# A change to a kernel

A Trainium2 kernel in raw Bass. Each change is traced through the code before it is run; then its result is given, and at the end why.

## The inputs

From the reference program:

~~~python
D_MODEL = 1024
BATCH = 1
SEQ = 512
DEPTH = 2
DEC_BATCH = 8
DEC_SEQ = 8
PAST_LEN = 4096
PAGE_SIZE = 128
N_MIXERS = 2
N_MLSTM = (DEPTH + 1) // 2
N_S5 = DEPTH // 2
M_HEADS = 8
QK_DIM = D_MODEL // 2
V_DIM = D_MODEL
DK = QK_DIM // M_HEADS
DV = V_DIM // M_HEADS
MLSTM_CHUNK = 64
IN_COLS = 2 * QK_DIM + 2 * V_DIM + 2 * M_HEADS
S5_GROUP = 16
S5_GROUPS = D_MODEL // S5_GROUP
S5_STATE = 64
DT_MIN = 0.001
DT_MAX = 0.1
D_FF = 4 * D_MODEL
EPS = 1e-6
kernel_name = "mlstm_s5_hybrid_decode_step"
~~~

The reference program's inputs, by name, type and shape:

~~~text
x_prompt: float32 [1, 512, 1024]
x_sample: float32 [8, 8, 1024]
state_mlstm_C: float32 [1, 8, 8, 64, 128]
state_mlstm_n: float32 [1, 8, 8, 64]
state_mlstm_m: float32 [1, 8, 8]
state_s5_re: float32 [1, 8, 64, 64]
state_s5_im: float32 [1, 8, 64, 64]
norm_mix_g: float32 [2, 1024]
norm_ffn_g: float32 [2, 1024]
norm_final_g: float32 [1024]
mlstm_w_in: float32 [1, 1024, 3088]
mlstm_b_i: float32 [1, 8]
mlstm_b_f: float32 [1, 8]
mlstm_head_norm_g: float32 [1, 1024]
mlstm_w_out: float32 [1, 1024, 1024]
s5_lambda_re: float32 [1, 64, 64]
s5_lambda_im: float32 [1, 64, 64]
s5_log_dt: float32 [1, 64]
s5_b_re: float32 [1, 64, 64, 16]
s5_b_im: float32 [1, 64, 64, 16]
s5_c_re: float32 [1, 64, 16, 64]
s5_c_im: float32 [1, 64, 16, 64]
s5_d: float32 [1, 1024]
s5_w_glu: float32 [1, 1024, 2048]
ffn_w_up: float32 [2, 1024, 4096]
ffn_w_down: float32 [2, 4096, 1024]
~~~

## The kernel

This version passes the check below. Parts that the changes do not touch are left out, as marked.

~~~python
from contextlib import ExitStack
import numpy as np
import concourse.bass as bass
from concourse import mybir
ALU = mybir.AluOpType
ACT = mybir.ActivationFunctionType
F32 = mybir.dt.float32
F32R = mybir.dt.float32r
P = 128
D = 1024
KT = D // P
B = 8
T = 8
TS = B * T
L = 512
N = TS + L
HN = N // 2
COLS = N // T
NB = L // P
# ... lines 20 to 26 left out
GC = 16
SP = 64
# ... lines 29 to 72 left out
V_MIX0, V_MIX1, V_FFN0, V_FFN1, V_FIN, V_HEAD, V_SKIP = range(7)
def build(nc, x_prompt, x_sample, st_C, st_n, st_m, st_re, st_im, g_mix, g_ffn, g_fin, w_in, b_i, b_f,
# ... lines 75 to 80 left out
    slab_in = w_in[0].rearrange("(k p) c -> p k c", p=P)
# ... lines 82 to 86 left out
    with ctx:
# ... lines 88 to 93 left out
        R = sb("R", [P, N])
        acc = sb("acc", [P, N])
        sqb = sb("sqb", [P, N])
        ident = sb("ident", [P, P])
        ones = sb("ones", [P, P])
        vec = sb("vec", [P, 7, KT])
        eps = sb("eps", [P, 1])
# ... lines 101 to 107 left out
        fin = sb("fin", [P, 8])
        A_RE, A_IM, CF_RE, CF_IM, MAG8, COS8, SIN8 = range(7)
        M0, BI, BF, DEC, MPT = 0, 9, 10, 11, 20
        with ExitStack() as early:
            xtok = sb("xtok", [P, 5, D], stack=early)
# ... lines 113 to 120 left out
        hid_hi = sb("hid_hi", [P, KT, N], F32R)
        hid_lo = sb("hid_lo", [P, KT, N], F32R)
        xg_stack = ExitStack()
        xg_hi = sb("xg_hi", [P, KT, N], F32R, stack=xg_stack)
        xg_lo = sb("xg_lo", [P, KT, N], F32R, stack=xg_stack)
        with ExitStack() as mixer:
            qkvo = sb("qkvo", [P, 25, N], stack=mixer)
# ... lines 128 to 195 left out
        with ExitStack() as s5_a:
            U2 = sb("U2", [P, G, COLS], stack=s5_a)
            with ExitStack() as un_mem:
                unat = sb("unat", [P, 6, N], stack=un_mem)
# ... lines 200 to 202 left out
        yv = [acc[:], sqb[:]] + [U2[:, 8 * k:8 * k + 8, :].rearrange("p g b -> p (g b)") for k in range(6)]
# ... lines 204 to 208 left out
            bblk = sb("bblk", [P, 2, GP, 2, GC], stack=taps_mem)
            ktap = sb("ktap", [P, KT, TAPS], stack=taps_mem)
        with ExitStack() as fin_mem:
            xf = sb("xf", [P, KT, N], stack=fin_mem)
# ... lines 213 to 218 stand in the diff
            return ap.rearrange("p (t b) -> p b t", t=T)
        def blocks(ap):
            return ap.rearrange("p (b t) -> p b t", t=T)
        pair_raw = (raw1[:], raw[:].rearrange("p s k c -> p (s k c)").rearrange("p (k c) -> p k c", c=2 * P))
# ... lines 223 to 235 left out
        def slab_ps(s):
            return ps[:, 2 * s:2 * s + 2, 0:HN]
        def sems(names):
            return [ctx.enter_context(nc.semaphore(n)) for n in names.split()]
        (x_in, x2_in, vec_in, lam_in, craw_in, nrow_in, gate_in, b_in, st5_in) = sems(
# ... lines 241 to 246 stand in the diff
            "whi_done w_ready slab_done")
        (sq_done, sq0_done, sq7_done, acc_done, xhi_done, xg_ready, stat_done, rms_done, R_ready) = sems(
            "sq_done sq0_done sq7_done acc_done xhi_done xg_ready stat_done rms_done R_ready")
        (scaled, squared, hhi_done, hid_ready) = sems(
            "scaled squared hhi_done hid_ready")
        (gate_pe, gate_act, am_ready, q4_clear, q4_ready, m_ready, dec_rhs, tk_pe, ex_ready) = sems(
            "gate_pe gate_act am_ready q4_clear q4_ready m_ready dec_rhs tk_pe ex_ready")
        (att_const, kv_done, kv_act, kv_dve, osig_act, osig_ready, us_done, us_arg, us_exp, es_ready) = sems(
            "att_const kv_done kv_act kv_dve osig_act osig_ready us_done us_arg us_exp es_ready")
        (ub_out, s_done, exp_done, p1_done, p_done, p_masked) = sems(
            "ub_out s_done exp_done p1_done p_done p_masked")
        (qblk_ready, ncol_ready, pv3_done, pv_done, ot3_act, ot_act, ot_ready, ssq_done, ms_ready, rstd_ready, htok_ready,
         ht_done, hf_ready) = sems(
            "qblk_ready ncol_ready pv3_done pv_done ot3_act ot_act ot_ready ssq_done ms_ready rstd_ready htok_ready ht_done "
            "hf_ready")
        (kws_ready, upa_done, upb_done, cb_done, c_new, n_pe, n_rows) = sems(
            "kws_ready upa_done upb_done cb_done c_new n_pe n_rows")
        (bb_done, pool_pre, taps_done, kt_act, taps_set, taps_out, h0_act) = sems(
            "bb_done pool_pre taps_done kt_act taps_set taps_out h0_act")
        (u_ready, y7_out, row_sel, r2_pe, r2_act, r2_ready, un_ready) = sems(
            "u_ready y7_out row_sel r2_pe r2_act r2_ready un_ready")
        (s5_set, gs_ready, gt_done, gt_ready, v_done, h_ready, cols_ready, hst_ready, sy_done, yev_ready) = sems(
            "s5_set gs_ready gt_done gt_ready v_done h_ready cols_ready hst_ready sy_done yev_ready")
        (ssend_pe, ssend_rows, sig_done, glu_done) = sems(
            "ssend_pe ssend_rows sig_done glu_done")
        (fin_pe, fin_act, fin_ready, xf_ready, yt_done, y_act, y_dve, y_out, out_done) = sems(
            "fin_pe fin_act fin_ready xf_ready yt_done y_act y_dve y_out out_done")
        (pair_sums, hid_sums, x_added) = sems(
            "pair_sums hid_sums x_added")
        blk_in, ub_in, raw_in, ps_free, c_in, c_out, y2_out = (
# ... lines 277 to 281 left out
        class Steps:
            def __init__(self, eng, own):
                self.eng, self.own, self.n = eng, own, 0
            def link(self, ins):
                self.n += 1
                ins.then_inc(self.own, 1)
                self.eng.wait_ge(self.own, self.n)
        def load_slab(sp, base, j, src):
            s = base % 2
            if base >= 2:
                sp.wait_ge(w_ready, split_no(base) - 2 + 2 * j)
            sp.dma_start(raw[:, s], src).then_inc(raw_in[s], 16)
        def split_hi(act, base, j):
            s = base % 2
            if base >= 2:
                act.wait_ge(slab_done, product_no(base) - 2 + 2 * j)
            act.wait_ge(raw_in[s], 16 * raw_no(base) + 16 * j)
            nc.scalar.activation(whi[:, s], raw[:, s], ACT.Copy).then_inc(whi_done, 1)
        def split_lo(dve, base, j):
            s = base % 2
            dve.wait_ge(whi_done, split_no(base) + 2 * j)
            nc.vector.tensor_tensor(wlo[:, s], raw[:, s], whi[:, s].bitcast(F32),
                                    ALU.subtract).then_inc(w_ready, 1)
        def product(pe, base, j, rhs, ready=None, ks=range(KT)):
            s = base % 2
            hi, lo = rhs
            if 0 in ks:
                pe.wait_ge(w_ready, split_no(base) + 2 * j)
                if base >= 2:
                    pe.wait_ge(ps_free[s], base // 2 + j)
            for k in ks:
                if ready:
                    pe.wait_ge(ready[0], ready[1] + k + 1)
                for n, (w, a) in enumerate(((whi, hi), (whi, lo), (wlo, hi))):
                    for c in range(2):
                        last = nc.tensor.matmul(ps[:, 2 * s + c, 0:HN], w[:, s, k, :],
                                                a[:, k, c * HN:(c + 1) * HN],
                                                start=(k == 0 and n == 0), stop=(k == KT - 1 and n == 2))
            if KT - 1 in ks:
                last.then_inc(slab_done, 1)
        def stats(pe, stage):
            pe.wait_ge(acc_done, ACC0[stage + 1])
            for c in range(2):
                last = nc.tensor.matmul(ps[:, 4 + c, 0:HN], ones[:], acc[:, c * HN:(c + 1) * HN],
                                        start=True, stop=True)
# ... lines 327 to 333 stand in the diff
            nc.vector.reciprocal(R[:], R[:]).then_inc(R_ready, 1)
            dve.wait_ge(R_ready, n + 1)
        def gain(v, k):
            return vec[:, v, k:k + 1] if isinstance(k, int) else vec[:, v, bass.ds(k, 1)]
        def tile(a, k):
# ... lines 339 to 347 stand in the diff
                base += step * q
                eng.wait_ge(ps_free[base % 2], base // 2 + 1 + step * j)
        def prep_hi(act, q, j, stage, n, v):
            wait_x(act, stage, q, j)
            k = q + 2 * j
            nc.scalar.activation(tile(xg_hi, k), tile(x, k), ACT.Identity,
                                 scale=gain(v, k)).then_inc(xhi_done, 1)
        def prep_lo(dve, k, n, v):
# ... lines 356 to 362 stand in the diff
            wait_x(pool, stage, 0)
            nc.gpsimd.tensor_tensor(acc[:], x[:, 0], x[:, 0], ALU.mult).then_inc(acc_done, 1)
            for k in range(1, ACC0[stage + 1] - n0):
                pool.wait_ge(acc_done, n0 + k)
                wait_x(pool, stage, k)
                nc.gpsimd.tensor_tensor(sqb[:], x[:, k], x[:, k], ALU.mult).then_inc(sq_done, 1)
                pool.wait_ge(sq_done, n0 - (stage - 1) + k)
                nc.gpsimd.tensor_tensor(acc[:], acc[:], sqb[:], ALU.add).then_inc(acc_done, 1)
        def last_squares(dve, stage):
            wait_x(dve, stage, KT - 1)
            nc.vector.tensor_tensor(R[:], x[:, KT - 1], x[:, KT - 1], ALU.mult).then_inc(sq7_done, 1)
# ... lines 374 to 379 left out
        FILL = {0: 16, 6: 10, 7: 10}
        OFF = [0, 512, 1024, 896]
        block = ctx.enter_context(nc.Block())
        @block.sync
# ... lines 384 to 394 stand in the diff
                                 st_n[0, 2 * b4 + b2]).then_inc(nrow_in, 16)
            with nc.allow_non_contiguous_dma(reason="80 numbers"):
                sp.dma_start(gs[:, M0:M0 + B], st_m[0].rearrange("b h -> h b")).then_inc(gate_in, 16)
                sp.dma_start(gs[:, BI:BI + 1], b_i.rearrange("a h -> h a")).then_inc(gate_in, 16)
                sp.dma_start(gs[:, BF:BF + 1], b_f.rearrange("a h -> h a")).then_inc(gate_in, 16)
            for ri, a in enumerate((c_re, c_im)):
# ... lines 401 to 403 left out
            load_slab(sp, 2, 0, slab_in[:, :, P:2 * P])
            load_slab(sp, 3, 0, slab_in[:, :, 2 * P:3 * P])
            with sp.Fori(0, 10) as j:
                for q in range(2):
                    load_slab(sp, 4 + q, j, slab_in[:, :, bass.ds((3 + q) * P + j * (2 * P), P)])
            sp.wait_ge(m_ready, 1)
            sp.dma_start(d_ub, qkvo[0:8, 24, TS:N]).then_inc(ub_out, 16)
            def load_u_row(h):
# ... lines 412 to 415 left out
                sp.dma_start(Ub[h % 2], d_ub[h:h + 1, :].to_broadcast([P, L])).then_inc(ub_in[h % 2], 16)
# ... lines 417 to 422 left out
            def load_state(h):
                s = h % 2
                if h < 2:
                    sp.wait_ge(slab_done, 25)
# ... lines 427 to 512 left out
            def s5_loads():
# ... lines 514 to 517 left out
                for hf in range(2):
                    for ri, a in enumerate((st_re, st_im)):
                        sp.dma_start(srow[:, 2 * ri + hf, :],
                                     a[0].rearrange("b (a g) p -> (b a) (g p)", g=2)[hf * P:(hf + 1) * P]).then_inc(st5_in, 16)
# ... lines 522 to 553 left out
            sp.wait_ge(slab_done, product_no(I_GLU) - 1)
# ... lines 555 to 590 left out
            for hf in range(2):
                for ri, a in enumerate((s_re, s_im)):
                    sp.dma_start(a[0].rearrange("b (a g) p -> (b a) (g p)", g=2)[hf * P:(hf + 1) * P],
                                 srow[:, 2 * ri + hf, :]).then_inc(out_done, 16)
# ... lines 595 to 611 left out
        def _(pool):
            own = Steps(pool, pool_step)
            own.link(nc.gpsimd.memset(ident[:], 0.0))
            nc.gpsimd.affine_select(out=ident[:], in_=ident[:], compare_op=ALU.not_equal, fill=1.0, base=0,
                                    pattern=[[-1, P]], channel_multiplier=1).then_inc(const_done, 1)
            nc.gpsimd.memset(ones[:], 1.0)
            nc.gpsimd.memset(gs[:, 8:9], 0.0)
            nc.gpsimd.memset(eps[:], EPS).then_inc(const_done, 1)
# ... lines 620 to 625 stand in the diff
            own.link(nc.gpsimd.memset(SEL[:], 1.0))
            nc.gpsimd.affine_select(out=SEL[:], in_=SEL[:], compare_op=ALU.is_equal, fill=0.0, base=0,
                                    pattern=[[-1, H], [0, P]], channel_multiplier=1)
            nc.gpsimd.memset(Qblk[:], 0.0)
# ... lines 630 to 636 left out
            own.link(nc.gpsimd.tensor_copy(Msk[:].rearrange("s (b t) -> s b t", b=B),
                                           MB[:].unsqueeze(2).to_broadcast([TS, B, T])))
            nc.gpsimd.affine_select(out=Msk[:], in_=Msk[:], compare_op=ALU.is_ge, fill=0.0, base=0,
                                    pattern=[[1, TS]], channel_multiplier=-1).then_inc(att_const, 1)
            pool.wait_ge(slab_done, 25)
            nc.gpsimd.memset(Vtok[:, :, :, DV:E1], 1.0).then_inc(att_const, 1)
            pool.wait_ge(osig_act, 1)
            for h in range(H):
                nc.gpsimd.tensor_scalar(qkvo[:, 16 + h], qkvo[:, 16 + h], 1.0, 0.5, ALU.add, ALU.mult).then_inc(osig_ready, 1)
# ... lines 646 to 656 left out
            def keys(h):
# ... lines 658 to 665 left out
                nc.gpsimd.tensor_tensor(Kblk[:, s], Kws[0:TS, s, 0, :].unsqueeze(1).to_broadcast([TS, B, DK]),
                                        MB[:].unsqueeze(2).to_broadcast([TS, B, DK]), ALU.mult).then_inc(kws_ready, 1)
# ... lines 668 to 674 left out
            nc.gpsimd.tensor_tensor(es, es, Msk[:].unsqueeze(1).to_broadcast([TS, H, TS]), ALU.mult).then_inc(es_ready, 1)
# ... lines 676 to 709 left out
            pool.wait_ge(slab_done, pair_product(7, 7))
# ... lines 711 to 768 left out
            pool.wait_ge(slab_done, product_no(PLAIN[1] + 7))
            own.link(nc.gpsimd.memset(bblk[:], 0.0))
            own.link(nc.gpsimd.memset(ktap[:, :, 0:PAD], 0.0))
            for g2 in range(2):
                hf = slice(g2 * SP, (g2 + 1) * SP)
# ... lines 774 to 793 left out
            a8 = [PW[:, ri, T:T + 1, :].to_broadcast([P, B, GP]) for ri in range(2)]
# ... lines 795 to 798 left out
                last = nc.gpsimd.tensor_tensor(hN[:, ri], hN[:, ri], tmp[2 + ri], ALU.add)
                if not ri:
                    own.link(last)
            last.then_inc(pool_pre, 1)
# ... lines 803 to 812 stand in the diff
        def _(act):
            own = Steps(act, act_step)
            for v, a in ((V_MIX0, g_mix), (V_FFN0, g_ffn), (V_HEAD, g_head), (V_SKIP, s5_d)):
                n = a.shape[0] * KT
                act.dma_start(vrow[v * KT:v * KT + n, :], a.rearrange("v (k p) -> (v k) p", p=P)).then_inc(vec_in, 16)
            act.dma_start(vrow[V_FIN * KT:(V_FIN + 1) * KT, :], g_fin.rearrange("(k p) -> k p", p=P)).then_inc(vec_in, 16)
# ... lines 819 to 837 stand in the diff
            split_hi(act, 4, 0)
            act.wait_ge(gate_pe, 1)
            gz = halves(gw[:, GT1, :])
            act.wait_ge(gate_in, 48)
            own.link(nc.scalar.activation(gz, ps[0:8, 6:8, 0:HN], ACT.Abs, bias=gs[:, BF:BF + 1]))
            own.link(nc.scalar.activation(gw[:, GT1, :], gw[:, GT1, :], ACT.Exp, scale=-1.0))
            nc.scalar.activation(gw[:, GT1, :], gw[:, GT1, :], ACT.Ln, bias=ones[0:8, 0:1]).then_inc(gate_act, 1)
            split_hi(act, 5, 0)
            split_hi(act, 6, 0)
            act.wait_ge(m_ready, 1)
            nc.scalar.activation(gs[:, DEC:DEC + B], gs[:, DEC:DEC + B], ACT.Exp).then_inc(gate_act, 1)
            with act.Fori(1, 9) as j:
                for q in range(2):
                    split_hi(act, 5 + q, j)
            split_hi(act, 23, 0)
            split_hi(act, 24, 0)
# ... lines 854 to 859 left out
            nc.scalar.activation(dcy[DK:P], ps[DK:P, 6, 0:64].rearrange("p (h b c) -> p h b c", h=H, c=2)[:, :, :, 1],
                                 ACT.Copy).then_inc(ex_ready, 1)
            act.wait_ge(ps_free[0], 12)
            act.wait_ge(ps_free[1], 11)
# ... lines 864 to 866 left out
            act.wait_ge(ps_free[1], 12)
            act.wait_ge(ps_free[0], 13)
            nc.scalar.activation(qkvo[:, 22:24, :], qkvo[:, 22:24, :], ACT.Tanh, scale=0.5).then_inc(osig_act, 1)
            for i in range(0, 12, 2):
                act.wait_ge(kv_done, i + 1)
                r = 2 * (i % 4)
                if i < 4:
                    nc.scalar.activation(Ktok[:, 1:5, i, :], ps[:, r, :].rearrange("p (i c) -> p i c", i=NB), ACT.Copy)
                    nc.scalar.activation(Ktok[0:TS, 0, i, :], ps[0:TS, r + 1, 0:P], ACT.Copy).then_inc(kv_act, 1)
                else:
                    nc.scalar.activation(Vtok[:, 1:5, i - 4, 0:DV], ps[:, r, :].rearrange("p (i c) -> p i c", i=NB), ACT.Copy)
                    nc.scalar.activation(Vtok[0:TS, 0, i - 4, 0:DV], ps[0:TS, r + 1, 0:P], ACT.Copy).then_inc(kv_act, 1)
# ... lines 879 to 887 left out
            def head_hi(h):
                act.wait_ge(hf_ready, h + 1)
                nc.scalar.activation(hid_hi[:, h], qkvo[:, 16 + h], ACT.Copy).then_inc(hhi_done, 1)
# ... lines 891 to 895 left out
            for h in range(H + 1):
# ... lines 897 to 905 left out
                if h < H:
# ... lines 907 to 909 left out
                    nc.scalar.activation(OT[:, 1:4, :], ps[:, 4, 0:3 * E1].rearrange("p (i c) -> p i c", i=3),
                                         ACT.Copy).then_inc(ot3_act, 1)
                    act.wait_ge(pv_done, h + 1)
                    nc.scalar.activation(OT[:, 4, :], ps[:, 5, 0:E1], ACT.Copy)
                    nc.scalar.activation(Is[:], ps[0:TS, 5, 2 * E1:3 * E1], ACT.Copy, scale=EX[0:TS, 0, 64 + h:65 + h]).then_inc(ot_act, 1)
# ... lines 915 to 918 left out
            nc.scalar.activation(TK[0:H, 1, 0:DK], ps[0:H, 7, 0:DK], ACT.Copy).then_inc(n_rows, 1)
# ... lines 920 to 923 left out
            def up_act(base, j, e):
                s = base % 2
                act.wait_ge(slab_done, product_no(base) + 2 * j)
                nc.scalar.activation(halves(rbuf[:]), slab_ps(s), ACT.Relu).then_inc(ps_free[s], 1)
                split_hi(act, base + 2, j)
                act.wait_ge(scaled, 1 + e)
                nc.scalar.activation(qbuf[:], tbuf[:], ACT.Square).then_inc(squared, 1)
                act.wait_ge(squared, 1 + e)
            def gains_out(k):
# ... lines 933 to 939 left out
                nc.scalar.activation(GT[s].rearrange("p (r q) c -> p r (q c)", r=2), ps[:, GB[k]:GB[k] + 2, :],
                                     ACT.Copy).then_inc(gt_ready, 1)
            def plain_act():
                for f in (2, 3):
                    up, down = PLAIN[f - 2], PLAIN[f - 2] + 8
                    with act.Fori(0, 4) as j:
                        for q in range(2):
                            up_act(up + q, j, 8 * f + q + 2 * j)
                            nc.scalar.activation(tile(hid_hi, q + 2 * j), qbuf[:], ACT.Copy).then_inc(hhi_done, 1)
# ... lines 949 to 957 left out
                nc.scalar.activation(h0[:].rearrange("p r b g -> p (r b g)"), ps[:, 4, :], ACT.Copy).then_inc(h0_act, 1)
                for r in range(2):
                    nc.scalar.activation(ktap[:, 4 * r:4 * r + 4, PAD:TAPS], ps[:, 6 + r, :].rearrange("p (k c) -> p k c", k=4),
                                         ACT.Copy).then_inc(kt_act, 1)
# ... lines 962 to 965 left out
            def up_hi(slab):
                e, b = behind(slab), blocks_before(slab)
                if e in (0, 1):
                    act.wait_ge(slab_done, pair_product(4 * b - 1, 7 if e else 3))
                    act.wait_ge(blk_in[0], raw1_loads(4 * b - 1, 2))
                else:
                    act.wait_ge(slab_done, product_no(slab) - 2)
                    act.wait_ge(raw_in[slab % 2], 16 * raw_no(slab))
                nc.scalar.activation(whi[:, slab % 2], up_raw(slab), ACT.Copy).then_inc(whi_done, 1)
            def a11_hi(p):
                act.wait_ge(blk_in[p % 2], pair_loads(p))
                if p:
                    act.wait_ge(slab_done, pair_product(p - 1, 1))
                nc.scalar.activation(wx_hi[:, 0], quads(p)[0], ACT.Copy).then_inc(whi_done, 1)
            def s12_hi(p):
                b, j = divmod(p, PAIRS_F)
                act.wait_ge(pair_sums, 4 * p + 3)
                act.wait_ge(slab_done, pair_product(p - 1, 3) if j else product_no(UP[b] + 6))
                nc.scalar.activation(two(whi[:, 1]), wsum[:, 0:2], ACT.Copy).then_inc(whi_done, 1)
            def s34_hi(p):
                act.wait_ge(pair_sums, 4 * p + 4)
                if p:
                    act.wait_ge(slab_done, pair_product(p - 1, 6))
                nc.scalar.activation(wx_hi[:, 1:3], wsum[:, 2:4], ACT.Copy).then_inc(whi_done, 1)
            def a2_hi(p):
                b, j = divmod(p, PAIRS_F)
                act.wait_ge(slab_done, pair_product(p - 1, 7) if j else product_no(UP[b] + 7))
                nc.scalar.activation(two(whi[:, 0]), pair_raw[p % 2][:, 4:8].rearrange("p k (m c) -> p m k c", m=2),
                                     ACT.Copy).then_inc(whi_done, 1)
            def final_tile(k):
                wait_x(act, 4, k)
                if k < 7:
# ... lines 998 to 1000 left out
                    nc.scalar.activation(sq, x[:, k], ACT.Square).then_inc(sq0_done, 1)
                nc.scalar.activation(xf[:, k], x[:, k], ACT.Identity, scale=gain(V_FIN, k)).then_inc(xf_ready, 1)
            def block_act(b):
                l, f = layer(b)
                for e in range(8):
                    slab, kk = UP[b] + e, e // 2
                    act.wait_ge(slab_done, product_no(slab))
                    nc.scalar.activation(halves(rbuf[:]), slab_ps(slab % 2), ACT.Relu).then_inc(ps_free[slab % 2], 1)
# ... lines 1009 to 1019 left out
                    if e % 2 == 0:
                        if f or kk:
                            act.wait_ge(hid_ready, hid_count(b, kk - 1, 3))
                        nc.scalar.activation(hB[:, 0:2].rearrange("p n c -> p (n c)"), tbuf[:], ACT.Square).then_inc(squared, 1)
# ... lines 1024 to 1026 left out
                        nc.scalar.activation(hB_hi[:, kk, 3], hB[:, 4], ACT.Copy).then_inc(hhi_done, 1)
                    else:
                        nc.scalar.activation(hB[:, 2:4].rearrange("p n c -> p (n c)"), tbuf[:], ACT.Square).then_inc(squared, 1)
                        act.wait_ge(squared, tile_count(b, e))
                        nc.scalar.activation(hB_hi[:, kk, 1:3], hB[:, 2:4], ACT.Copy).then_inc(hhi_done, 1)
                        act.wait_ge(hid_sums, 8 * b + 2 * kk + 2)
                        nc.scalar.activation(hB_hi[:, kk, 4:7], hB[:, 5:8], ACT.Copy).then_inc(hhi_done, 1)
# ... lines 1034 to 1053 left out
            def y_hi(k):
                act.wait_ge(yn_in[k], 16 * T + 16)
                nc.scalar.activation(blocks(hid_hi[:, k]), steps(yv[k]), ACT.Copy).then_inc(hhi_done, 1)
            act.wait_ge(r2_pe, 1)
            nc.scalar.activation(R2[:], ps[:, 6, 0:COLS], ACT.Sqrt, bias=eps[:, 0:1], scale=1.0 / D).then_inc(r2_act, 1)
            def columns(k):
# ... lines 1060 to 1066 left out
                nc.scalar.activation(Hst[:, s, :, :, 0:B], h0[:, :, :, g].rearrange("p r b g -> p r g b"),
                                     ACT.Copy).then_inc(cols_ready, 1)
# ... lines 1069 to 1098 left out
            nc.scalar.activation(prow[:], ps[0:2 * GP, 5, 0:P], ACT.Copy).then_inc(ssend_rows, 1)
            with act.Fori(0, 4) as j:
                for q in range(2):
                    base = I_GLU + 2 * q
                    split_hi(act, base + 2, 2 * j)
                    act.wait_ge(slab_done, product_no(base) + 4 * j)
                    act.wait_ge(ps_free[0], I_GLU // 2 + 1 + q + 2 * j)
                    nc.scalar.activation(halves(gbuf[:]), slab_ps(1), ACT.Tanh, scale=0.5).then_inc(ps_free[1], 1)
                    split_hi(act, base + 3, 2 * j)
                    prep_hi(act, q, j, 3, 2, V_FFN1)
# ... lines 1109 to 1113 left out
            nc.scalar.activation(fin[0:TS, 0:1], ps[0:TS, 4, 0:1], ACT.Sqrt, bias=eps[0:TS, 0:1], scale=1.0 / D)
            nc.scalar.activation(fin[:, 1:5], ps[:, 4, 2:10:2], ACT.Sqrt, bias=eps[:, 0:1], scale=1.0 / D).then_inc(fin_act, 1)
            act.wait_ge(fin_ready, 1)
            for i in range(5):
                n = TS if i == 0 else P
                act.wait_ge(yt_done, i + 1)
                nc.scalar.activation(finished[i][:, 0:512], ps[0:n, YB[i], :], ACT.Copy, scale=fin[0:n, i:i + 1]).then_inc(y_act, 1)
        @block.vector
        def _(dve):
            own = Steps(dve, dve_step)
            V = nc.vector
# ... lines 1125 to 1140 stand in the diff
            dtb = dt2[:, 1, :].unsqueeze(2).to_broadcast([GP, 2, SP])
            for r in range(2):
                last = V.tensor_tensor(lg[:, 2 + r, :].rearrange("a (b p) -> a b p", b=2),
                                       lg[:, r, :].rearrange("a (b p) -> a b p", b=2), dtb, ALU.mult)
            last.then_inc(lam_dve, 1)
            dve.wait_ge(lam_dve, 1)
            for r, shift in ((7, 0.0), (8, 0.25)):
                own.link(V.tensor_scalar(t6, lidt, 1.0 / (2 * np.pi), shift, ALU.mult, ALU.add))
                own.link(V.tensor_scalar(t6, t6, MAGIC, None, ALU.add))
                own.link(V.tensor_scalar(t6, t6, -MAGIC, None, ALU.add))
                own.link(V.scalar_tensor_tensor(lg[:, r, :], t6, -TWO_PI_HI, lidt, ALU.mult, ALU.add))
# ... lines 1152 to 1164 stand in the diff
            split_lo(dve, 4, 0)
            def pair_in(j):
                for q in range(2):
                    scale_in(3 + q, j, 2 + q + 2 * j)
                    split_lo(dve, 5 + q, j)
            dve.wait_ge(gate_pe, 1)
            dve.wait_ge(gate_in, 48)
            V.tensor_scalar(halves(gw[:, LI, :]), ps[0:8, 4:6, 0:HN], gs[:, BI:BI + 1], None, ALU.add)
            dve.wait_ge(gate_act, 1)
            own.link(V.tensor_scalar(halves(gw[:, LF, :]), ps[0:8, 6:8, 0:HN], gs[:, BF:BF + 1], 0.0, ALU.add, ALU.min))
            own.link(V.tensor_tensor(gw[:, LF, :], gw[:, LF, :], gw[:, GT1, :], ALU.subtract))
# ... lines 1176 to 1202 left out
            def c_columns(ri):
                dve.wait_ge(craw_pe, ri + 1)
                for g2 in range(2):
                    hf = slice(g2 * SP, (g2 + 1) * SP)
# ... lines 1207 to 1246 left out
            dve.wait_ge(const_done, 2)
            V.tensor_tensor(gw[:, LF, 0:64].rearrange("k (h b) -> k h b", h=H),
                            ident[0:8, 0:8].unsqueeze(2).to_broadcast([8, H, B]),
                            gs[:, DEC:DEC + B].unsqueeze(1).to_broadcast([8, H, B]), ALU.mult).then_inc(dec_rhs, 1)
# ... lines 1251 to 1305 left out
            def gated_lo(h):
                dve.wait_ge(hhi_done, h + 1)
                V.tensor_tensor(hid_lo[:, h], qkvo[:, 16 + h], hid_hi[:, h].bitcast(F32), ALU.subtract).then_inc(hid_ready, 1)
            dve.wait_ge(us_done, 1)
            V.tensor_tensor(Es.rearrange("s (h t) -> s h t", h=H), ps[0:TS, 7, :].rearrange("s (h t) -> s h t", h=H),
                            TK[0:TS, 0, 0:H].unsqueeze(2).to_broadcast([TS, H, TS]), ALU.add).then_inc(us_arg, 1)
# ... lines 1312 to 1430 left out
            def up_even(b, e):
                kk = e // 2
                dve.wait_ge(squared, tile_count(b, e))
                V.tensor_tensor(hB[:, 4], hB[:, 1], hB[:, 0], ALU.subtract).then_inc(hid_sums, 1)
                dve.wait_ge(hhi_done, hid_count(b, kk, 1))
                V.tensor_tensor(hB_lo[:, kk, 0:4:3], hB[:, 1:5:3], hB_hi[:, kk, 0:4:3].bitcast(F32), ALU.subtract).then_inc(hid_ready, 1)
            def hidden_sums(b, e):
# ... lines 1438 to 1442 left out
                V.scalar_tensor_tensor(hB[:, 7], hB[:, 5], -1.0, hB[:, 3], ALU.mult, ALU.subtract).then_inc(hid_sums, 1)
            def hidden_lo(b, e, n):
# ... lines 1445 to 1449 left out
                V.tensor_tensor(hB_lo[:, kk, t], hB[:, t.start + 1:t.stop + 1], hB_hi[:, kk, t].bitcast(F32),
                                ALU.subtract).then_inc(hid_ready, 1)
            def block_dve(b):
                l, f = layer(b)
                p = 4 * b
                for e in range(8):
# ... lines 1456 to 1459 left out
                    dve.wait_ge(ps_free[slab % 2], slab // 2 + 1)
                    V.tensor_tensor(tbuf[:], rbuf[:], R[:], ALU.mult).then_inc(scaled, 1)
# ... lines 1462 to 1531 left out
            def normalised(k):
                dve.wait_ge(u2_in[k // 2], 16)
                u = U2[:, 8 * k:8 * k + 8, :]
                V.tensor_tensor(u, u, R2P.unsqueeze(1).to_broadcast([P, 8, COLS]), ALU.mult).then_inc(un_ready, 1)
# ... lines 1536 to 1562 left out
            def y_lo(k):
                dve.wait_ge(hhi_done, HID0[1] - KT + 1 + k)
                dve.wait_ge(sy_done, 6 if k < 4 else 8)
                V.tensor_tensor(blocks(hid_lo[:, k]), steps(yv[k]), blocks(hid_hi[:, k].bitcast(F32)), ALU.subtract).then_inc(hid_ready, 1)
# ... lines 1567 to 1575 left out
            with dve.Fori(0, 4) as j:
                for q in range(2):
                    base = I_GLU + 2 * q
                    split_lo(dve, base + 2, 2 * j)
                    dve.wait_ge(ps_free[1], base // 2 + 1 + 2 * j)
# ... lines 1581 to 1583 left out
                    dve.wait_ge(slab_done, product_no(base) + 1 + 4 * j)
                    V.tensor_tensor(halves(tb2[:]), slab_ps(0), halves(sbuf[:]), ALU.mult).then_inc(glu_done, 1)
                    dve.wait_ge(glu_done, 1 + q + 2 * j)
                    k = q + 2 * j
                    V.tensor_tensor(tile(x, k), tile(x, k), tb2[:], ALU.add).then_inc(ps_free[0], 1)
# ... lines 1589 to 1593 left out
            V.reciprocal(fin[0:TS, 0:1], fin[0:TS, 0:1])
            V.reciprocal(fin[:, 1:5], fin[:, 1:5]).then_inc(fin_ready, 1)
            dve.wait_ge(fin_ready, 1)
            for i in range(5):
                n = TS if i == 0 else P
                dve.wait_ge(yt_done, i + 1)
                V.tensor_scalar(finished[i][:, 512:1024], ps[0:n, YB[i] + 1, :], fin[0:n, i:i + 1], None, ALU.mult).then_inc(y_dve, 1)
        @block.tensor
        def _(pe):
            pe.wait_ge(const_done, 1)
            def warm_up(n):
                for _ in range(n):
                    nc.tensor.transpose(ps[:, 6, 0:P], ident[:], ident[:])
# ... lines 1607 to 1646 stand in the diff
            for g in range(2):
                for c in range(2):
                    last = nc.tensor.matmul(ps[0:8, 4 + 2 * g + c, 0:HN], ident[:, GATE_ROW + 8 * g:GATE_ROW + 8 * g + 8],
                                            qkvo[:, 24, c * HN:(c + 1) * HN], start=True, stop=True)
            last.then_inc(gate_pe, 1)
            def pair_in(j):
                for q in range(2):
                    product(pe, 3 + q, j, xg)
            def c_turn(ri):
                for k in range(KT):
                    last = nc.tensor.transpose(ps[:, 6 + k // 4, k % 4 * P:(k % 4 + 1) * P],
                                               craw[:, ri, k].rearrange("p a b -> p (a b)"), ident[:])
# ... lines 1659 to 1681 left out
            nc.tensor.matmul(ps[:, 6, 0:64], ones[0:8, :], gw[:, LF, 0:64], start=True, stop=True).then_inc(tk_pe, 1)
# ... lines 1683 to 1687 left out
            pe.wait_ge(ps_free[0], 13)
            pe.wait_ge(ps_free[1], 12)
            pe.wait_ge(ex_ready, 2)
            for i in range(12):
# ... lines 1692 to 1699 left out
                nc.tensor.transpose(ps[0:TS, r + 1, 0:P], qkvo[:, 4 + i, 0:TS], ident[:]).then_inc(kv_done, 1)
# ... lines 1701 to 1725 left out
            def heads_out(h):
# ... lines 1727 to 1732 left out
                nc.tensor.transpose(ps[:, 7, 448:512], Htok[0:TS, 0, :], ident[0:TS, 0:TS]).then_inc(ht_done, 1)
# ... lines 1734 to 1801 left out
            nc.tensor.transpose(ps[0:H, 7, 0:DK], nP[:], ident[0:DK, 0:DK]).then_inc(n_pe, 1)
# ... lines 1803 to 1861 left out
            def token_sums(a):
                for c in range(0, N, 64):
                    hf, i = (0, 0) if c == 0 else ((c - TS) // 64 % 2, 1 + (c - TS) // P)
# ... lines 1865 to 1867 left out
            def block_pe(b):
# ... lines 1869 to 1885 left out
                for j in range(4):
# ... lines 1887 to 1891 left out
                    if j == 0:
# ... lines 1893 to 1895 left out
                        last.then_inc(slab_done, 1)
                    else:
                        quad_product(X, a11, B11, True).then_inc(slab_done, 1)
# ... lines 1899 to 1901 left out
                    quad_product(Z, s1, T1, True).then_inc(slab_done, 1)
                    pe.wait_ge(x_added, PRODUCTS * p + 1)
                    if j == 0:
# ... lines 1905 to 1910 left out
                        quad_product(X, s2, T2, False, (3,), True).then_inc(slab_done, 1)
                        quad_product(Y, a12, B21, False, (3,)).then_inc(slab_done, 1)
                    else:
                        quad_product(X, s2, T2, False, range(4), True).then_inc(slab_done, 1)
                        pe.wait_ge(w_ready, pair_split(p, 4))
                        quad_product(Y, a12, B21, True).then_inc(slab_done, 1)
                    pe.wait_ge(x_added, PRODUCTS * p + 3)
                    quad_product(X, s3, T3, False, range(4), True).then_inc(slab_done, 1)
                    quad_product(Z, s4, B22, False, (3,) if j == 0 else range(4), True).then_inc(slab_done, 1)
# ... lines 1920 to 1923 left out
                    quad_product(X, a22, T4, False, range(4), True).then_inc(slab_done, 1)
# ... lines 1925 to 1927 left out
            def block_sums(k):
# ... lines 1929 to 1933 left out
                for q in range(4):
                    for ri in range(2):
                        for g2 in range(2):
                            hf = slice(g2 * SP, (g2 + 1) * SP)
# ... lines 1938 to 1968 left out
            for a in (acc, R):
                if a is R:
                    pe.wait_ge(sq7_done, 1)
                for i in range(T):
                    hf, c = slice(i // 4 * 64, i // 4 * 64 + 64), (7 - i % 4) * GC
# ... lines 1974 to 1976 left out
            pe.wait_ge(ps_free[0], I_GLU // 2 + 1)
            pe.wait_ge(ps_free[1], I_GLU // 2)
# ... lines 1979 to 2001 left out
            for i in range(4):
                nc.tensor.transpose(ps[:, 4, i * P:(i + 1) * P], hN[:, i // 2].rearrange("p b g -> p (b g)")[:, i % 2 * P:(i % 2 + 1) * P], ident[:])
            nc.tensor.transpose(ps[0:2 * GP, 5, 0:P], hP[:].rearrange("p r g -> p (r g)"), ident[:]).then_inc(ssend_pe, 1)
            product(pe, I_GLU, 0, hid, y_of, (KT - 1,))
            product(pe, I_GLU + 1, 0, hid, y_of, range(5, KT))
            with pe.Fori(0, 7) as j:
                for q in range(2):
                    product(pe, I_GLU + 2 + q, j, hid)
# ... lines 2010 to 2012 left out
            def turn(i, ks):
                cols = slice(0, TS) if i == 0 else slice(TS + (i - 1) * P, TS + i * P)
                n = cols.stop - cols.start
                for k in ks:
                    pe.wait_ge(xf_ready, k + 1)
                    last = nc.tensor.transpose(ps[0:n, YB[i] + k // 4, k % 4 * P:(k % 4 + 1) * P], xf[:, k, cols], ident[:])
                return last
# ... lines 2020 to 2026 stand in the diff
            turn(0, range(6, KT)).then_inc(yt_done, 1)
            turn(1, range(KT)).then_inc(yt_done, 1)
            for i in range(2, 5):
# ... lines 2030 to 2033 left out
_INS = ['x_prompt', 'x_sample', 'state_mlstm_C', 'state_mlstm_n', 'state_mlstm_m', 'state_s5_re', 'state_s5_im',
# ... lines 2035 to 2037 left out
_OUTS = [(1, L, D), (B, T, D), (1, 1, H, DK, DV), (1, 1, H, DK), (1, 1, H), (1, 1, G, SP), (1, 1, G, SP),
# ... lines 2039 to 2053 left out
~~~

## The check

Each version is built for the chip and then run in the instruction-level simulator with its race detector on. The run must end, and the outputs must be finite and agree with the reference within bounds. A version can fail by a data race, a semaphore race, a deadlock, NaN or inf, wrong values, a read of memory that it has not written, or a refusal by the build. The simulator fills memory that was never written with NaN and refuses most reads of bytes that still belong to an earlier tile.

## Change 1, to the kernel above

~~~diff
--- before.py
+++ after.py
@@ -213,6 +213,13 @@
             ybuf = sb("ybuf", [P, NB, D], stack=fin_mem)
         finished = [ys] + [ybuf[:, i] for i in range(NB)]
         ps = ctx.enter_context(nc.psum_tensor("ps", [P, 8, 512], F32))
+        XB = (0, 2, 4, 6, 2, 4, 6, 2)
+        def turned(b):
+            return ps[:, b:b + 2, :].rearrange("p a c -> p (a c)")[:, TS:TS + N]
+        ssq = sqb[:, 128:138].rearrange("p (h i) -> p h i", h=2)
+        ssum = sqb[:, 140:145]
+        diag = acc[:, 0:L].rearrange("p (i c) -> p i c", i=NB)
+        diag0 = sqb[0:TS, 0:TS]
         def halves(ap):
             return ap.rearrange("p (n c) -> p n c", n=2)
         def steps(ap):
@@ -241,6 +248,8 @@
             "x_in x2_in vec_in lam_in craw_in nrow_in gate_in b_in st5_in")
         (dve_step, act_step, pool_step) = sems(
             "dve_step act_step pool_step")
+        (xsq_done, diag_ready, x_act) = sems(
+            "xsq_done diag_ready x_act")
         (const_done, xt_done, x_ready, vec_pe, vec_ready, lam_pe, lam_act, lam_dve, craw_pe, craw_ready) = sems(
             "const_done xt_done x_ready vec_pe vec_ready lam_pe lam_act lam_dve craw_pe craw_ready")
         (whi_done, w_ready, slab_done) = sems(
@@ -327,7 +336,7 @@
             last.then_inc(stat_done, 1)
         def rms(act, n):
             act.wait_ge(stat_done, n + 1)
-            nc.scalar.activation(halves(R[:]), ps[:, 4:6, 0:HN], ACT.Sqrt, bias=eps[:, 0:1],
+            nc.scalar.activation(halves(R[:]) if n else R[:], ps[:, 4:6, 0:HN] if n else turned(4), ACT.Sqrt, bias=eps[:, 0:1],
                                  scale=1.0 / D).then_inc(rms_done, 1)
         def inv_rms(dve, n):
             dve.wait_ge(rms_done, n + 1)
@@ -339,9 +348,7 @@
             return a[:, k] if isinstance(k, int) else a[:, bass.ds(k, 1), :].rearrange("p a n -> p (a n)")
         X_SLABS = {1: (I_OUT, 1), 2: (I_FFN[0] + 40, 1), 3: (I_GLU + 1, 2)}
         def wait_x(eng, stage, q, j=0):
-            if stage == 0:
-                eng.wait_ge(x_ready, q + 1)
-            elif stage == 4:
+            if stage == 4:
                 eng.wait_ge(x_added, PRODUCTS * (20 + q // 2) + 6 + q % 2)
             else:
                 base, step = X_SLABS[stage]
@@ -356,7 +363,6 @@
             dve.wait_ge(xhi_done, KT * n + 1 + k)
             nc.vector.scalar_tensor_tensor(tile(xg_lo, k), tile(x, k), gain(v, k), tile(xg_hi, k).bitcast(F32),
                                            ALU.mult, ALU.subtract).then_inc(xg_ready, 1)
-        sq0 = [qkvo[:, 16 + k] for k in range(KT)]
         ACC0 = (0, 0, 8, 15, 23, 28)
         def square_sums(pool, stage):
             n0 = ACC0[stage]
@@ -384,11 +390,9 @@
         def _(sp):
             for hf, arrived in enumerate((x_in, x2_in)):
                 c = slice(hf * D // 2, (hf + 1) * D // 2)
+                sp.dma_start(xtok[:, 1:5, c], x_prompt[0].rearrange("(i p) d -> p i d", p=P)[:, :, c]).then_inc(arrived, 16)
                 sp.dma_start(xtok[0:TS, 0, c], x_sample.rearrange("b t d -> (b t) d")[:, c]).then_inc(arrived, 16)
-                for i in range(NB):
-                    sp.dma_start(xtok[:, 1 + i, c], x_prompt[0, i * P:(i + 1) * P, c]).then_inc(arrived, 16)
-            load_slab(sp, 0, 0, slab_in[:, :, 24 * P + 16 - P:24 * P + 16])
-            load_slab(sp, 1, 0, slab_in[:, :, 0:P])
+                load_slab(sp, hf, 0, slab_in[:, :, 24 * P + 16 - P:24 * P + 16] if hf == 0 else slab_in[:, :, 0:P])
             for b4 in range(4):
                 for b2 in range(2):
                     sp.dma_start(nrow[b4 * 8:b4 * 8 + 8, b2 * DK:(b2 + 1) * DK],
@@ -620,6 +624,7 @@
             own.link(nc.gpsimd.memset(gw[:, AM, :], 1.0))
             nc.gpsimd.memset(gw[:, AM, 0:TS + 1:T], 0.0).then_inc(am_ready, 1)
             pool.wait_ge(xt_done, KT)
+            pool.wait_ge(xsq_done, 10)
             nc.gpsimd.memset(Q4, 0.0).then_inc(q4_clear, 1)
             pool.wait_ge(q4_clear, 1)
             pool.wait_ge(craw_ready, 3)
@@ -803,10 +808,10 @@
             pool.wait_ge(pool_pre, 1)
             square_sums(pool, 3)
             squares = hB[:].rearrange("p (s h) c -> p s (h c)", h=2)
-            pool.wait_ge(sq0_done, KT + 2)
+            pool.wait_ge(sq0_done, 2)
             nc.gpsimd.tensor_tensor(acc[:], squares[:, 0], squares[:, 1], ALU.add).then_inc(acc_done, 1)
             for k in range(2, 6):
-                pool.wait_ge(sq0_done, KT + 1 + k)
+                pool.wait_ge(sq0_done, 1 + k)
                 pool.wait_ge(acc_done, ACC0[4] + k - 1)
                 nc.gpsimd.tensor_tensor(acc[:], acc[:], squares[:, k % 4], ALU.add).then_inc(acc_done, 1)
         @block.scalar
@@ -819,19 +824,41 @@
             act.dma_start(lg[:, 0, :], lam_re[0].rearrange("(a b) p -> a (b p)", b=2)).then_inc(lam_in, 16)
             act.dma_start(lg[:, 1, :], lam_im[0].rearrange("(a b) p -> a (b p)", b=2)).then_inc(lam_in, 16)
             act.dma_start(dt2[:, 0, :], log_dt[0].rearrange("(a b) -> a b", b=2)).then_inc(lam_in, 16)
+            act.wait_ge(const_done, 2)
+            nc.scalar.activation(fin[:, 0:1], eps[:], ACT.Sqrt)
+            def token_squares(hf, i):
+                n = P if i else TS
+                nc.scalar.activation(qkvo[0:n, 14 + 5 * hf + i, 0:L], xtok[0:n, i, hf * L:(hf + 1) * L], ACT.Square,
+                                     accum_out=ssq[0:n, hf, i:i + 1]).then_inc(xsq_done, 1)
+            def turned_hi(k):
+                act.wait_ge(xt_done, k + 1)
+                nc.scalar.activation(xg_hi[:, k], turned(XB[k]), ACT.Identity, scale=gain(V_MIX0, k)).then_inc(xhi_done, 1)
+            def turned_copy(k):
+                nc.scalar.activation(x[:, k], turned(XB[k]), ACT.Copy).then_inc(x_act, 1)
+            act.wait_ge(x_in, 32)
+            token_squares(0, 0)
             act.wait_ge(vec_ready, 1)
-            for k in range(KT):
-                prep_hi(act, k, 0, 0, 0, V_MIX0)
-                nc.scalar.activation(sq0[k], x[:, k], ACT.Square).then_inc(sq0_done, 1)
-                if k in (3, 5):
-                    split_hi(act, (k - 3) // 2, 0)
+            for k in range(4):
+                turned_hi(k)
+            split_hi(act, 0, 0)
+            turned_copy(3)
+            for i in range(1, 5):
+                token_squares(0, i)
+            act.wait_ge(x2_in, 32)
+            token_squares(1, 0)
+            for k in range(4, KT):
+                turned_hi(k)
+            turned_copy(7)
+            split_hi(act, 1, 0)
+            for i in range(1, 5):
+                token_squares(1, i)
+            split_hi(act, 2, 0)
+            rms(act, 0)
             act.wait_ge(lam_in, 48)
             nc.scalar.activation(dt2[:, 1, :], dt2[:, 0, :], ACT.Exp).then_inc(lam_act, 1)
             act.wait_ge(lam_dve, 1)
             nc.scalar.activation(lg[:, 4, :], lg[:, 2, :], ACT.Exp)
             nc.scalar.activation(lg[:, 16, :], lg[:, 2, :], ACT.Exp, scale=float(T)).then_inc(lam_act, 1)
-            rms(act, 0)
-            split_hi(act, 2, 0)
             split_hi(act, 3, 0)
             act.wait_ge(lam_dve, 2)
             nc.scalar.activation(lg[:, 10:12, :], lg[:, 7:9, :], ACT.Sin).then_inc(lam_act, 1)
@@ -1125,16 +1152,37 @@
             lr, li, lrdt, lidt, mag, t6, t9, t19 = (lg[:, n, :] for n in (0, 1, 2, 3, 4, 6, 9, 19))
             dve.wait_ge(vec_pe, 1)
             V.tensor_copy(vec[:].rearrange("p v k -> p (v k)"), ps[:, 4, 0:56]).then_inc(vec_ready, 1)
-            for k in range(KT + 1):
-                if k < KT:
-                    r = 2 * (k % 2)
-                    dve.wait_ge(xt_done, k + 1)
-                    V.tensor_copy(x[:, k, TS:N], ps[:, r, :])
-                    V.tensor_copy(x[:, k, 0:TS], ps[:, r + 1, 0:TS]).then_inc(x_ready, 1)
-                if k:
-                    prep_lo(dve, k - 1, 0, V_MIX0)
-                if k in (5, KT):
-                    split_lo(dve, 0 if k == 5 else 1, 0)
+            def turned_lo(k):
+                dve.wait_ge(xhi_done, k + 1)
+                V.scalar_tensor_tensor(xg_lo[:, k], turned(XB[k]), gain(V_MIX0, k), xg_hi[:, k].bitcast(F32), ALU.mult,
+                                       ALU.subtract).then_inc(xg_ready, 1)
+            def turned_copy(k):
+                V.tensor_copy(x[:, k], turned(XB[k])).then_inc(x_ready, 1)
+            for k in range(3):
+                turned_lo(k)
+                turned_copy(k)
+            split_lo(dve, 0, 0)
+            for k in range(3, 6):
+                turned_lo(k)
+            turned_copy(4)
+            turned_lo(6)
+            turned_lo(7)
+            turned_copy(5)
+            split_lo(dve, 1, 0)
+            turned_copy(6)
+            dve.wait_ge(xsq_done, 10)
+            V.tensor_tensor(ssum[0:TS, 0:1], ssq[0:TS, 0, 0:1], ssq[0:TS, 1, 0:1], ALU.add)
+            own.link(V.tensor_tensor(ssum[:, 1:5], ssq[:, 0, 1:5], ssq[:, 1, 1:5], ALU.add))
+            V.tensor_tensor(diag0, ident[0:TS, 0:TS], ssum[0:TS, 0:1].to_broadcast([TS, TS]), ALU.mult)
+            V.tensor_tensor(diag, ident[:].unsqueeze(1).to_broadcast([P, NB, P]),
+                            ssum[:, 1:5].unsqueeze(2).to_broadcast([P, NB, P]), ALU.mult).then_inc(diag_ready, 1)
+            def scale_in(base, j, t):
+                s = base % 2
+                dve.wait_ge(slab_done, base + 1 + 2 * j)
+                V.tensor_tensor(halves(tile(qkvo, t)), slab_ps(s), halves(R[:]), ALU.mult).then_inc(ps_free[s], 1)
+            split_lo(dve, 2, 0)
+            inv_rms(dve, 0)
+            scale_in(0, 0, 24)
             dve.wait_ge(vec_pe, 2)
             V.tensor_copy(nT[:], ps[:, 7, 0:32]).then_inc(vec_ready, 1)
             dve.wait_ge(lam_act, 1)
@@ -1152,13 +1200,6 @@
                 own.link(V.scalar_tensor_tensor(lg[:, r, :], t6, -TWO_PI_LO, lg[:, r, :], ALU.mult, ALU.add))
             own.link(V.tensor_scalar(lg[:, 8, :], lg[:, 8, :], float(np.pi / 2), None, ALU.add))
             V.tensor_scalar(lg[:, 7:9, :], lg[:, 7:9, :], 3.1415925, -3.1415925, ALU.min, ALU.max).then_inc(lam_dve, 1)
-            def scale_in(base, j, t):
-                s = base % 2
-                dve.wait_ge(slab_done, base + 1 + 2 * j)
-                V.tensor_tensor(halves(tile(qkvo, t)), slab_ps(s), halves(R[:]), ALU.mult).then_inc(ps_free[s], 1)
-            inv_rms(dve, 0)
-            scale_in(0, 0, 24)
-            split_lo(dve, 2, 0)
             scale_in(1, 0, 0)
             split_lo(dve, 3, 0)
             scale_in(2, 0, 1)
@@ -1607,40 +1648,47 @@
             warm_up(20)
             pe.wait_ge(vec_in, 16 * 5)
             nc.tensor.transpose(ps[:, 4, 0:56], vrow[:], ident[0:56, 0:56]).then_inc(vec_pe, 1)
-            warm_up(20)
-            pe.wait_ge(x_in, 16 * 5)
-            def squares_sum(k):
-                if k == 0:
-                    pe.wait_ge(vec_ready, 1)
-                    pe.wait_ge(const_done, 2)
-                pe.wait_ge(sq0_done, k + 1)
-                for c in range(2):
-                    last = nc.tensor.matmul(ps[:, 4 + c, 0:HN], ones[:], sq0[k][:, c * HN:(c + 1) * HN],
-                                            start=(k == 0), stop=(k == KT - 1))
-                if k == KT - 1:
-                    last.then_inc(stat_done, 1)
-            for k in range(KT):
-                r = 2 * (k % 2)
-                if k >= 2:
-                    pe.wait_ge(x_ready, k - 1)
-                if k == 4:
-                    pe.wait_ge(x2_in, 16 * 5)
+            warm_up(8)
+            def turn_x(k):
+                t = turned(XB[k])
                 for i in range(NB):
-                    nc.tensor.transpose(ps[:, r, i * P:(i + 1) * P], xtok[:, 1 + i, k * P:(k + 1) * P], ident[:])
-                nc.tensor.transpose(ps[:, r + 1, 0:TS], xtok[0:TS, 0, k * P:(k + 1) * P],
-                                    ident[0:TS, 0:TS]).then_inc(xt_done, 1)
-                if k >= 2:
-                    squares_sum(k - 2)
+                    nc.tensor.transpose(t[:, TS + i * P:TS + (i + 1) * P], xtok[:, 1 + i, k * P:(k + 1) * P], ident[:])
+                nc.tensor.transpose(t[:, 0:TS], xtok[0:TS, 0, k * P:(k + 1) * P], ident[0:TS, 0:TS]).then_inc(xt_done, 1)
+            xg, hid = (xg_hi, xg_lo), (hid_hi, hid_lo)
+            def first_product(k):
+                product(pe, 0, 0, xg, (xg_ready, 0), (k,))
+            pe.wait_ge(x_in, 32)
+            turn_x(0)
+            turn_x(1)
+            pe.wait_ge(vec_ready, 1)
+            turn_x(2)
+            turn_x(3)
+            for _ in range(18):
+                nc.tensor.transpose(ps[:, 7, 2 * P:3 * P], ident[:], ident[:])
+            pe.wait_ge(x_ready, 1)
+            first_product(0)
+            first_product(1)
+            pe.wait_ge(x2_in, 32)
+            for k, (lo, copied, n) in enumerate(((2, x_ready, 2), (3, x_ready, 3), (4, x_act, 1), (5, x_ready, 4))):
+                pe.wait_ge(xg_ready, lo)
+                pe.wait_ge(copied, n)
+                turn_x(4 + k)
+                if k:
+                    first_product(k + 1)
+            for k in range(5, KT):
+                first_product(k)
+            pe.wait_ge(x_act, 2)
+            product(pe, 1, 0, xg, None, range(4))
+            pe.wait_ge(x_ready, 5)
+            pe.wait_ge(diag_ready, 1)
+            r = turned(4)
+            nc.tensor.matmul(r[:, 0:TS], ones[0:TS, :], diag0, start=True, stop=True)
+            nc.tensor.matmul(r[:, TS:TS + 3 * P], ones[:], acc[:, 0:3 * P], start=True, stop=True)
+            nc.tensor.matmul(r[:, TS + 3 * P:N], ones[:], acc[:, 3 * P:L], start=True, stop=True).then_inc(stat_done, 1)
+            product(pe, 1, 0, xg, None, range(4, KT))
             pe.wait_ge(nrow_in, 16 * 8)
+            pe.wait_ge(x_ready, 6)
             nc.tensor.transpose(ps[:, 7, 0:32], nrow[:], ident[0:32, 0:32]).then_inc(vec_pe, 1)
-            pe.wait_ge(x_ready, KT - 1)
-            xg, hid = (xg_hi, xg_lo), (hid_hi, hid_lo)
-            product(pe, 0, 0, xg, (xg_ready, 0), range(KT - 2))
-            for k in range(KT - 2, KT):
-                squares_sum(k)
-            product(pe, 0, 0, xg, (xg_ready, 0), range(KT - 2, KT))
-            pe.wait_ge(x_ready, KT)
-            product(pe, 1, 0, xg)
             product(pe, 2, 0, xg)
             pe.wait_ge(vec_ready, 2)
             pe.wait_ge(R_ready, 1)
@@ -2020,7 +2068,7 @@
             pe.wait_ge(ps_free[0], N_SLABS // 2 + 1)
             pe.wait_ge(ps_free[1], N_SLABS // 2)
             turn(0, range(6))
-            pe.wait_ge(sq0_done, KT + 7)
+            pe.wait_ge(sq0_done, 7)
             token_sums(tbuf)
             pe.wait_ge(sq7_done, 2)
             token_sums(R).then_inc(fin_pe, 1)
~~~

### Trace

1. The hunks in order:
   - 213: `XB`, `turned(b)`, and `ssq`/`ssum`/`diag0` in `sqb`, `diag` in `acc`.
   - 241: semaphores `xsq_done`, `diag_ready`, `x_act`.
   - 327: `rms` stage 0 reads `turned(4)`.
   - 339, 356: the stage 0 arm of `wait_x` and `sq0` are dropped.
   - 384: `xtok` loads become two DMAs per half, with a slab load after each.
   - 620: Pool also waits `xsq_done` 10 before `Q4`.
   - 803, 2020: `sq0_done` counts fall by KT.
   - 819: ACT takes token squares, `xg_hi`, and copies of tiles 3 and 7.
   - 1125, 1152: DVE takes `xg_lo`, six copies and the diagonals; `scale_in` moves earlier.
   - 1607: PE turns four tiles ahead, interleaves product 0, and does the statistics through the diagonals.

2. `turned(b)`. TS=64, N=576, so it spans flat columns 64..639: bank b 64..511, then bank b+1 0..127. The sample turn writes bank b 64..127. Prompt turns i=0,1,2 start at 128, 256, 384, and i=3 writes bank b+1 0..127. No PE output crosses a bank. The statistics write bank 4 64..127, bank 4 128..511 (384 columns) and bank 5 0..127. The Trainium skill's PSUM page limits one matmul to one bank; all of these comply.

3. DMA counts. Each half issues two DMAs of 16 on its own semaphore. ACT and PE wait 32, the full sum. Destination `xtok[:, 1:5, c]` is [128,4,512], matching the source view `(i p) d -> p i d`. Row p of block i becomes column 64+128i+p, the order of the old code.

4. Slot reuse of PSUM. DVE copies in the order 0,1,2,4,5,6, so `x_ready` 1..6 mean those tiles; ACT gives `x_act` 1 for tile 3 and 2 for tile 7.
   - Trip 0: turn 4 into bank 2 (old tile 1) waits `xg_ready` 2, `x_ready` 2.
   - Trip 1: turn 5 into 4 (old 2) waits 3, 3.
   - Trip 2: turn 6 into 6 (old 3) waits `xg_ready` 4, `x_act` 1.
   - Trip 3: turn 7 into 2 (old 4) waits `xg_ready` 5, `x_ready` 4, which is tile 4.

   The ACT read for `xg_hi` precedes `xg_ready` through `xhi_done`. Product 0 writes banks 0,1 after `x_ready` 1. Product 1 writes banks 2,3 after `x_act` 2 and `xg_ready` 8 (via `first_product(7)`). The statistics write 4,5 after `x_ready` 5, tile 5. The `nrow` turn into bank 7 waits `x_ready` 6, tile 6. Vec in bank 4 is protected by `vec_ready` 1 before `turn_x(2)`. Write-after-read on the same bytes is closed everywhere.

5. Does the chain deadlock? ACT hi 0..3 need turns 0..3, which need only `x_in` and `vec_ready`. `split_hi(0)` needs slab 0, so DVE `split_lo(0)` proceeds and `first_product(0)` gets `w_ready`. Turn 4 gives hi4; turn 5 needs lo2/copy 2; turn 6 needs lo3 and ACT's copy 3, both issued before hi4 is required. DVE does lo3, lo4, lo5, copy 4; turn 7 then has `x_ready` 4. hi7, copy 7 and `split_hi(1)` follow, while DVE does lo6, lo7, copy 5, `split_lo(1)`. No cycle.

6. The tail. ACT finishes `xsq_done` 10, then `split_hi(2)` needs `slab_done` 1 from `first_product(7)`. DVE sets `diag_ready`; PE, in the middle of product 1, does the statistics; `rms(0)` follows. DVE `split_lo(2)`, `inv_rms(0)`, `scale_in(0)` release `ps_free[0]` 1 for product 2. DVE waits `vec_pe` 2, which PE issues before product 2. `lam_act` 1 comes after `rms(0)`, and DVE is past `inv_rms` by then. This closes too.

7. Product 1 is split `range(4)`, `range(4, KT)`, with start matmuls between. Those hit banks 4,5 and the product's groups are in 2,3, so no accumulation bits are cleared. Product 0 sits in 0,1 while turns go to 2..7. Closed.

8. Statistics values. `accum_out` writes `ssq[0:n, hf, i]`; sample rows 0..63 go to column 0 and DVE reads only `[0:TS, ., 0:1]` there. The link after the second add orders the sums before the diagonals, as the adds run in one FIFO. `ones.T @ diag` broadcasts each token's sum to all partitions. `diag0` (columns 0..63), `ssq` (128..137) and `ssum` (140..144) are disjoint. `ones` is ordered through ACT's `const_done` 2, `xsq_done`, `diag_ready`.

9. Memory. Squares land in `qkvo` 14..23; `scale_in` writes those tiles after `R_ready`, later than the squares. Reads of `xtok` now extend to `xsq_done` 10, and Pool adds that wait before `Q4`. `acc` and `sqb` are next used in later stages, past product 1. `fin[:, 0:1]` is a dummy write, whose rows 0..63 are overwritten by ACT at the end. The allocation lines in 101..107 and 113..120 are left out.

10. Operands. `turned_lo` has one PSUM tensor input, `xg_hi` in SBUF and an SBUF pointer scalar: legal for VectorE. `ident`/`ssum` start at partition 0 in both inputs.

11. `sq0_done`: early increments vanish (8), and waits KT+2, KT+1+k, KT+7 become 2, 1+k, 7. These agree. `xhi_done` and `xg_ready` still total 8 in this stage. No printed line still waits for `x_ready` above 6.

12. Bank sharing. After `turn_x(3)`, PE does 18 transposes into `ps[:, 7, 2 * P:3 * P]`, while `turned_hi(3)`, released by `xt_done` 4, reads bank 7 columns 0..127. Nothing orders those. ACT's `turned_copy(7)` can likewise overlap DVE's `turned_lo(7)` on banks 2,3. By the Trainium skill's PSUM page, both are collisions on the chip even with disjoint columns or with two reads. The bytes do not conflict: columns 256..383 against 0..127, and read against read. A detector that works by bytes stays silent; one that models banks would report B. This is not closed by any wait and remains the real risk.

13. Weighing: every byte-level order, count and value closes. The riskiest ordinary access is turn 7 into bank 2, closed by `(5, x_ready, 4)`. The dummy transposes in bank 7 avoid the live columns, so the bytes never overlap; the remaining exposure is a bank-level check. The forecast is a pass, with a data race by bank conflict as the main alternative.

Verdict before the run: it passes the check (chance of passing: 64 in 100).

### Result

The version failed with a data race.

~~~text
PsumBankConflict: PSUM bank conflict (core 0): Activation READ(ps) and the earlier PE WRITE(ps) both use PSUM bank 7, partitions 0-31, and nothing orders them: the earlier instruction is PE instruction #67 and engine Activation is only synchronized with PE instructions through #49.
Prior Instruction I-5506 :  PE Matmult out=[dt.float32@ps_set+3840:[[4096, 128], [1, 128]]] in=[dt.float32@ident_set:[[128, 128], [1, 128]], dt.float32@ident_set:[[128, 128], [1, 128]]] start_tensor_calc=True stop_tensor_calc=True is_transpose=True tile_size=(128, 128) tile_position=(0, 0) 
Current Instruction I-1367 : ACT Activation wait:S[xt_done]>=4 out=[dt.float32r@xg_hi_set+1728:[[4608, 128], [1, 576]]] in=[dt.float32@ps_set+3136:[[4096, 128], [1, 576]], 0, dt.float32@vec_set+3:[[56, 128], [1, 1]], 0] func=ActivationFunctionType.Identity  update:S[xhi_done]++1
~~~

## Trying a fix

Step 12 found this fault: PE #67 is a dummy write into bank 7, and the `xg_hi` read behind `xt_done` 4 is ordered only through #49. The dummies need a bank with no reader, bank 0 after `x_ready` 1; step 12's ACT/DVE read pairs need `xg_ready`.

~~~diff
--- before.py
+++ after.py
@@ -835,4 +835,5 @@
                 nc.scalar.activation(xg_hi[:, k], turned(XB[k]), ACT.Identity, scale=gain(V_MIX0, k)).then_inc(xhi_done, 1)
             def turned_copy(k):
+                act.wait_ge(xg_ready, k + 1)
                 nc.scalar.activation(x[:, k], turned(XB[k]), ACT.Copy).then_inc(x_act, 1)
             act.wait_ge(x_in, 32)
@@ -1664,7 +1665,7 @@
             turn_x(2)
             turn_x(3)
+            pe.wait_ge(x_ready, 1)
             for _ in range(18):
-                nc.tensor.transpose(ps[:, 7, 2 * P:3 * P], ident[:], ident[:])
-            pe.wait_ge(x_ready, 1)
+                nc.tensor.transpose(ps[:, 0, 0:P], ident[:], ident[:])
             first_product(0)
             first_product(1)
~~~

After `x_ready` 1 every reader of tile 0 is done, and the first product overwrites bank 0 with `start`. ACT copies 3 and 7 now follow DVE's low parts, which need only earlier ACT work: `split_hi(0)` precedes copy 3, and `split_lo(1)` follows `turned_lo(7)`, so no cycle appears. Every printed sharing of a bank in this stage is then ordered. What remains is a memory overlap or an ordering in left-out lines that the first fault hid. Chance of passing: 84 in 100.

The patched version passed the check.

The run confirms that moving the dummies to bank 0 behind `x_ready` 1 clears the reported conflict; the patched version was not run on a chip. The patch cures the fault. "step 12's ACT/DVE read pairs" is loose: step 12 names only tile 7. No run tested the `xg_ready` wait alone. It gives up the overlap of ACT's copies with `turned_lo`, and the fill before `x_ready` 1; a DVE wait on `x_act` in `turned_lo`, for tiles 3 and 7 only, is another place for that order.

## Why change 1 failed

The bank rule of the Trainium skill's PSUM page decides the case: two engines may not use one bank and quadrant unordered, whatever the columns, and two reads collide as well. That second half covers ACT's copies of tiles 3 and 7 against `turned_lo`. Before the change, `warm_up` wrote bank 6 before any tile was turned, and only DVE read the turned tiles.

A chip could be harmed too (not run). The PSUM page reports `PSUM_COLLISION`, status 1004 and wrong data in the colliding read. Whether the dummies overlap ACT's read of tile 3 in time is not shown: ACT first takes tiles 0 to 2, and no wait keeps the two apart.

The trace in hindsight. Step 12 found the exact pair and wrote "Nothing orders those". Step 13 then went wrong in the weighing, with "the bytes never overlap; the remaining exposure is a bank-level check", and forecast a pass. The PSUM page says that disjoint columns still collide, and the run reports the bank conflict as a data race. The unguarded `for _ in range(18):` right after `turn_x(3)` was enough to forecast a data race.

Step 4's "closed everywhere" holds only for bytes, as it says; it did not check banks.

Step 12's second fault is real by the same rule, though no run shown reported it: ACT's `turned_copy(7)` and DVE's `turned_lo(7)` both read banks 2 and 3 unordered. Tile 3 has the same pair in banks 6 and 7, which step 12 missed. The patched version has neither, since `act.wait_ge(xg_ready, k + 1)` makes ACT's copy wait for DVE's low part.

To carry over. When a change adds or moves a PSUM access, such as filler PE transposes or a second engine's read of a turned tile, check every PSUM bank and quadrant for an unordered access by another engine, whatever the columns and even for two reads.
